# A change to a kernel

A Trainium2 kernel in raw Bass. Each change is traced through the code before it is run; then its result is given, and at the end why.

## The inputs

From the reference program:

~~~python
D_MODEL = 1024
BATCH = 1
SEQ = 256
DEPTH = 2
N_MEM = 256
HEAD_DIM = 64
EPS = 1e-6
MASK_VALUE = -1e9
LB_FLOOR = 1e-30
FOX_W = D_MODEL // 4
FOX_H = FOX_W // HEAD_DIM
FOX_BLOCK = 128
HG_W = D_MODEL // 4
HG_H = HG_W // HEAD_DIM
HG_K = HEAD_DIM
HG_V = HEAD_DIM
HG_CHUNK = 64
M2_W = D_MODEL // 2
M2_P = HEAD_DIM
M2_H = M2_W // M2_P
M2_G = 2
M2_N = 128
M2_CONV = 4
M2_CHUNK = 128
M2_CONV_CH = M2_W + 2 * M2_G * M2_N
D_MIX = FOX_W + HG_W + M2_W
IN_SPLITS = (FOX_W, FOX_W, FOX_W, FOX_H, HG_W, HG_W, HG_W, HG_W, M2_W, M2_CONV_CH, M2_H)
D_IN = 3 * FOX_W + FOX_H + 4 * HG_W + M2_W + M2_CONV_CH + M2_H
XA_H = 4
XA_D = D_MODEL // XA_H
D_FF = 128 * ((8 * D_MODEL // 3 + 127) // 128)
N_EXPERTS = 8
TOP_K = 2
MOE_BLOCK = 128
N_DENSE = (DEPTH + 1) // 2
N_MOE = DEPTH // 2
kernel_name = 'hybrid_fox_hgrn2_ssd_moe_trunk'
~~~

The reference program's inputs, by name, type and shape:

~~~text
x: float32 [1, 256, 1024]
mem: float32 [1, 256, 1024]
mix_norm_w: float32 [2, 1024]
w_in: float32 [2, 1024, 3340]
fox_f_bias: float32 [2, 4]
fox_norm_w: float32 [2, 256]
hg_lb_raw: float32 [2, 256]
hg_norm_w: float32 [2, 256]
m2_conv_w: float32 [2, 4, 1024]
m2_conv_b: float32 [2, 1024]
m2_dt_bias: float32 [2, 8]
m2_a_log: float32 [2, 8]
m2_d: float32 [2, 8]
m2_norm_w: float32 [2, 512]
w_out: float32 [2, 1024, 1024]
xa_norm_w: float32 [2, 1024]
xa_mem_norm_w: float32 [2, 1024]
xa_w_q: float32 [2, 1024, 1024]
xa_w_kv: float32 [2, 1024, 2048]
xa_w_o: float32 [2, 1024, 1024]
ffn_norm_w: float32 [2, 1024]
ffn_w1: float32 [1, 1024, 5632]
ffn_w2: float32 [1, 2816, 1024]
moe_router: float32 [1, 1024, 8]
moe_w1: float32 [1, 8, 1024, 5632]
moe_w2: float32 [1, 8, 2816, 1024]
final_norm_w: float32 [1024]
~~~

## The kernel

This version passes the check below. Parts that the changes do not touch are left out, as marked.

~~~python
from contextlib import ExitStack
import numpy as np
import concourse.bass as bass
from concourse import mybir
ALU = mybir.AluOpType
ACT = mybir.ActivationFunctionType
F32 = mybir.dt.float32
F32R = mybir.dt.float32r
U32 = mybir.dt.uint32
AX = mybir.AxisListType
P = 128
D = 1024
# ... lines 13 to 21 left out
EPS = 1e-6
# ... lines 23 to 67 left out
PROJ = (("gate_small", "R"), ("hq_hf", "T"), ("fq_fk", "T"), ("fv_hi", "R"), ("xbc0", "T"), ("xbc1", "T"),
        ("z", "R"), ("xk0", "T"), ("xk1", "T"), ("xv0", "R"), ("out0", "R"), ("out1", "R"), ("xv1", "R"),
        ("xq0", "T"), ("xq1", "T"), ("xo0", "R"), ("xo1", "R"))
PIDX = {name: i for i, (name, _) in enumerate(PROJ)}
PAIRS = {"out0": "out1", "xo0": "xo1"}
CHUNKS = [(a, c) for name, _ in PROJ if name not in PAIRS.values()
# ... lines 74 to 76 left out
assert len(PROJ) == LIN
_PER_LAYER = (("mix_w", 8), ("xa_w", 8), ("mem_w", 8), ("ffn_w", 8), ("out_w", 8), ("conv_w", 32), ("conv_b", 8),
# ... lines 79 to 96 left out
def constants():
# ... lines 98 to 102 left out
    parts = [np.eye(P, dtype=np.float32), np.full((P, 28), -0.5), np.broadcast_to(np.arange(P), (P, P)),
# ... lines 104 to 106 left out
    return np.concatenate([p.astype(np.float32) for p in parts], axis=1)
# ... lines 108 to 114 left out
def build(nc, x, mem, par, con, lvl, lin_w, ffn_w, out):
    groups = []
    for layer in range(DEPTH):
        groups += [(name, layer) for name, _ in PROJ]
# ... lines 119 to 125 left out
    def chunk0(layer, name=None):
        base = layer * (LIN_CHUNKS + FFN_CHUNKS)
        return base + (LIN_CHUNKS if name is None else CIDX[name, 0])
    def last_chunk(layer, name):
        return layer * (LIN_CHUNKS + FFN_CHUNKS) + CIDX[name, 1]
    MOE0 = chunk0(1)
# ... lines 132 to 134 left out
    with ExitStack() as ctx:
# ... lines 136 to 198 left out
        def par_(name, layer=None):
            a, b = PCOL[name if layer is None else (name, layer)]
            return params[:, a:b]
# ... lines 202 to 221 left out
        Ql = carve(14368, 2, 2 * S)
        Kl = carve(15392, 2, 2 * S)
# ... lines 224 to 291 left out
        ssq = small_(20)
# ... lines 293 to 340 left out
        ss_ready = sem("ss_ready")
# ... lines 342 to 499 left out
        def turn_no(layer, what):
            i = ("mix", "mem", "mixed", "xa", "ffn").index(what)
            return 24 * layer + 4 * i + (4 if layer and i else 0)
        def rows_no(layer, what):
            i = ("mix", "mem", "heads", "m2", "xa", "ffn").index(what)
# ... lines 505 to 507 left out
        def tile_bank(what, t, b):
            return 4 + b if t == 0 else b if what == "ffn" else 2 + b
# ... lines 510 to 513 left out
        def _(sp):
# ... lines 515 to 521 left out
            for layer in range(DEPTH):
                for c in range(LIN_CHUNKS):
                    load(chunk0(layer, PROJ[0][0]) + c, lin_w[layer * LIN_CHUNKS + c])
# ... lines 525 to 532 left out
                if layer == 0:
                    for c in range(FFN_CHUNKS):
                        load(chunk0(0) + c, ffn_w[0, c])
            sp.wait_ge(xa_o, 8)
            def load_experts(p):
                ids = {}
                for n, (kind, i, c) in enumerate(STREAM):
# ... lines 540 to 553 left out
                    sp.dma_start(xraw_slots[slot], ffn_w[1 + e, c]).then_inc(x_loaded[slot], 16)
# ... lines 555 to 569 left out
        def _(pool):
# ... lines 571 to 574 left out
            def root(cols):
                pool.wait_ge(ss_ready, roots[0] + 1)
                roots[0] += 1
                ss, rs = (v.rearrange("p (t c) -> p t c", c=10)[:, :, cols] for v in (ssq, rstd))
# ... lines 579 to 581 left out
            def root_rows():
                pool.wait_ge(ss_ready, roots[0] + 1)
                roots[0] += 1
                nc.gpsimd.tensor_tensor(rstd[:, 0:NT], ssq[:, 0:NT], const("minus_half")[:, 0:NT],
# ... lines 586 to 612 left out
            def root_tile(t):
                pool.wait_ge(ss_ready, roots[0] + 1)
                roots[0] += 1
                nc.gpsimd.tensor_tensor(rstd[:, t:t + 1], ssq[:, t:t + 1], const("minus_half")[:, 0:1],
# ... lines 617 to 637 left out
        def _(act):
            split, squares, squared_no = [0], [0], [0]
            def split_to(n):
                while split[0] <= min(n, MOE0 - 1):
                    m = split[0]
                    act.wait_ge(slot_loaded[m % RING], 16 * (m // RING + 1))
                    if m >= HRING:
                        act.wait_ge(w_used, m - HRING + 1)
                    c = slice(0, width(m))
                    nc.scalar.activation(whi[:, m % HRING, c], raw[:, m % RING, c], ACT.Copy).then_inc(hi_ready, 1)
                    split[0] += 1
            def after(name, layer):
                split_to(last_chunk(layer, name) + HRING)
            def mean_square(src, by_dve=True):
# ... lines 652 to 655 left out
                nc.scalar.activation(sq[:, 1, :], src[:, 1, :], ACT.Square, scale=D ** -0.5,
                                     accum_out=ssq[:, 1:2]).then_inc(sq_act, 1)
            def square_tile(t, c=slice(0, D)):
# ... lines 659 to 661 left out
                nc.scalar.activation(xn[:, t, c], h[:, t, c], ACT.Square, scale=D ** -0.5,
                                     accum_out=ssq[:, t:t + 1]).then_inc(sq_act, 1)
            act.wait_ge(x_in, 16)
            mean_square(h, False)
            def scaled_unit(t, root):
                act.wait_ge(rs_ready, root)
                nc.scalar.activation(xn[:, t, 0:P], const("ident"), ACT.Copy, scale=rstd[:, t:t + 1]).then_inc(xn_act, 1)
            def turn_out(no, dst, w, parts=range(4)):
                for b in parts:
# ... lines 671 to 676 left out
            def turn_out_tile(layer, what, w, t, parts=range(4)):
                for b in parts:
                    act.wait_ge(turned, turn_no(layer, what) + 4 * t + b + 1)
                    for i in range(2):
                        k = 2 * b + i
                        ins = nc.scalar.activation(xTh[:, k, t * P:(t + 1) * P],
                                                   pb[:, tile_bank(what, t, b), i * P:(i + 1) * P], ACT.Copy,
                                                   scale=w[:, k:k + 1])
                    ins.then_inc(xT_hi, 1)
# ... lines 686 to 693 left out
            def split_high(p, i):
                n = SPLIT[i]
                slot, count = landed(p, n)
                act.wait_ge(x_loaded[slot], count)
# ... lines 698 to 703 left out
            for layer in range(DEPTH):
                mix_w, gate0 = par_("mix_w", layer), chunk0(layer, PROJ[0][0])
# ... lines 706 to 714 left out
                else:
                    square_tile(0)
                    split_to(gate0 + 1)
                    turn_out_tile(layer, "mix", mix_w, 0, range(2))
                    square_tile(1)
                    turn_out_tile(layer, "mix", mix_w, 0, range(2, 4))
                    act.wait_ge(w_used, chunk0(0) + FFN_CHUNKS)
                    act.dma_start(memrows, mem.rearrange("b (t p) d -> p (b t) d", p=P)).then_inc(mem_in, 16)
                    split_to(gate0 + 2)
                    turn_out_tile(layer, "mix", mix_w, 1)
# ... lines 725 to 740 left out
                nc.scalar.activation(aexp, par_("a_log", layer), ACT.Exp)
# ... lines 742 to 752 left out
                turn_out(turn_no(layer, "mem"), memTh, par_("mem_w", layer))
# ... lines 754 to 784 left out
                def last_tap(i):
                    cw, cb = par_("conv_w", layer), par_("conv_b", layer)
# ... lines 787 to 795 left out
                split_to(chunk0(layer, "xbc1") + HRING)
# ... lines 797 to 817 left out
                split_to(chunk0(layer, "z") + HRING)
# ... lines 819 to 832 left out
                split_to(chunk0(layer, "xk1") + HRING)
                take("xk1", layer, (tiles(kX[:, 4:8, :]), 0, 512, ACT.Copy, 1.0, None))
                turn_out(turn_no(layer, "mixed"), xTh, par_("out_w", layer), range(2))
                take("xv0", layer, (vX[:, :, 0:512], 0, 512, ACT.Copy, 1.0, None))
                turn_out(turn_no(layer, "mixed"), xTh, par_("out_w", layer), range(2, 4))
# ... lines 838 to 840 left out
                split_to(chunk0(layer, "xv1") + HRING)
                turn_out(turn_no(layer, "xa"), xTh, par_("xa_w", layer))
                take("xv1", layer, (vX[:, :, 512:1024], 0, 512, ACT.Copy, 1.0, None))
                def queries(i, c):
                    act.wait_ge(w_used, last_chunk(layer, f"xq{i}") + c)
                    k = 4 * i + 2 * c
                    nc.scalar.activation(qX[:, k:k + 2, :].rearrange("p a s -> p (a s)"),
                                         pb[:, bank(f"xq{i}", layer) + c, :], ACT.Copy,
                                         scale=256 ** -0.5).then_inc(lin_act if c else q_half, 1)
                def softmax_exp(hd):
                    act.wait_ge(xa_max, 4 * layer + hd + 1)
                    for t in range(NT):
                        n = 2 * hd + t
                        ins = nc.scalar.activation(Px[:, n, :], pb[:, 4 + hd, t * S:(t + 1) * S], ACT.Exp,
                                                   bias=nmax[:, n:n + 1], accum_out=rsum[:, n:n + 1])
                    ins.then_inc(xa_p, 1)
                def weights_turned(hd):
                    act.wait_ge(xa_pt, 4 * layer + hd + 1)
                    nc.scalar.activation(PTx[:, hd, :, :].rearrange("p m s -> p (m s)"), pb[:, 4 + hd, :],
                                         ACT.Copy).then_inc(xa_pta, 1)
                def outputs_hi(i):
                    act.wait_ge(xa_o, 4 * layer + 2 * i + 2)
                    nc.scalar.activation(xTh[:, 4 * i:4 * i + 4, :],
                                         pb[:, 4 + 2 * i:6 + 2 * i, :].rearrange("p b (a s) -> p (b a) s", a=2),
                                         ACT.Copy).then_inc(xa_oh, 1)
                queries(0, 0)
                split_to(last_chunk(layer, "xq1") - 1)
                queries(0, 1)
                split_to(last_chunk(layer, "xq1") + 1)
                queries(1, 0)
                softmax_exp(0)
                softmax_exp(1)
                split_to(last_chunk(layer, "xq1") + 2)
                queries(1, 1)
                weights_turned(0)
                weights_turned(1)
                softmax_exp(2)
                softmax_exp(3)
                split_to(last_chunk(layer, "xq1") + 3)
                outputs_hi(0)
                outputs_hi(1)
                split_to(last_chunk(layer, "xo1") + 1)
                if layer == DEPTH - 1:
                    nc.scalar.activation(rank_before, const("before"), ACT.Copy)
                    nc.scalar.activation(rank_ones, const("ones"), ACT.Copy).then_inc(rank_tables, 1)
                    split_high(0, 0)
# ... lines 887 to 894 stand in the diff
                if layer == 0:
                    for j in range(NF // 2):
                        split_to(chunk0(0) + 2 * j + 1 + HRING)
                        act.wait_ge(w_used, chunk0(0) + 2 * j + 2)
                        if j:
                            act.wait_ge(summed_ok, j)
                        b = 4 - 4 * (j % 2)
                        nc.scalar.activation(with_low, pb[:, b:b + 4, S:2 * S], ACT.Copy).then_inc(with_low_out, 1)
                        act.wait_ge(summed_ok, j + 1)
                        nc.scalar.activation(silu[:, j % 2, :, :], summed.rearrange("p (i a) s -> p i a s", a=2)[:, :, 0, :],
                                             ACT.Silu).then_inc(silu_ready, 1)
                        act.wait_ge(g_ready, j + 1)
                        nc.scalar.activation(hTh[:, 2 * j:2 * j + 2, :], gated[:, j % 2, :, :],
                                             ACT.Copy).then_inc(hT_hi, 1)
                    split_to(chunk0(0) + FFN_CHUNKS - 3 + HRING)
            def rows_hi(t):
                act.wait_ge(rs_ready, 8 * (DEPTH - 1) + 6 + t)
                nc.scalar.activation(xnh[:, t, :], h[:, t, :], ACT.Copy, scale=rstd[:, t:t + 1]).then_inc(xn_hi, 1)
            def columns_of(t, k, n, b):
                src = pb[:, b, 0:n * P].rearrange("p (k s) -> p k s", k=n)
                nc.scalar.activation(hT[:, t, k:k + n, :], src, ACT.Copy).then_inc(hT_act, 1)
            act.wait_ge(h_turned, 1)
            columns_of(0, 0, 4, 4)
            rows_hi(0)
            split_high(0, 1)
            act.wait_ge(h_turned, 3)
            columns_of(1, 0, 4, 6)
            act.wait_ge(h_turned, 4)
            columns_of(1, 4, 2, 7)
            for t in range(NT):
                act.wait_ge(rt_cols, t + 1)
                nc.scalar.activation(lgT[0:NE, t * P:(t + 1) * P], pb[0:NE, 4 + 2 * t, 0:P], ACT.Copy).then_inc(rt_copied, 1)
            rows_hi(1)
            split_high(0, 2)
            def experts(p):
                w = par_("ffn_w", 1)
                done = [HRING if p == 0 else HOMES]
                def splits_through(n):
                    while done[0] < NSPLIT and (done[0] < HOMES or SPLIT[done[0] - HOMES] <= n):
                        split_high(p, done[0])
                        done[0] += 1
                def first_hi_of(kind):
                    for r in (range(4) if kind == "H" else (4,)):
# ... lines 938 to 1044 left out
            for half in range(2):
                c = slice(half * 512, (half + 1) * 512)
                for t in range(NT):
                    act.wait_ge(last_added, more * 4 + (2 * half + t + 1))
                    i = 2 * half + t
                    ins = nc.scalar.activation(squared[:, t, c], h[:, t, c], ACT.Square,
                                               scale=D ** -0.5, accum_out=ssq[:, i:i + 1])
            ins.then_inc(sq_act, 1)
            act.wait_ge(fin_weighted, 1)
            act.wait_ge(rs_ready, 8 * DEPTH)
            nc.scalar.activation(xn[:, 1, 0:WEIGHTED], xn[:, 1, 0:WEIGHTED], ACT.Copy,
                                 scale=rstd[:, 1:2]).then_inc(fin_act, 1)
        @block.tensor
        def _(pe):
            ident = const("ident")
            upto, after, before, ones = const("upto"), const("after"), const("before"), const("ones")
            ones_after = consts[:, CCOL["ones"][0]:CCOL["ones"][0] + 2 * P]
            upto_ones = consts[:, CCOL["upto"][0]:CCOL["upto"][0] + 2 * P]
            pe.wait_ge(warm_ready, 1)
            for i in range(WARM):
                nc.tensor.matmul(pb[:, 2, 0:S], mT[:, 0, 0:P].bitcast(F32), mT[:, 0, 0:S].bitcast(F32), start=True, stop=True)
            pe.wait_ge(first_in, 32)
            def turn(no, rows, parts=range(4)):
                if rows == rows_no(0, "mix") and 0 in parts:
                    pe.wait_ge(xn_half, 1)
                else:
                    pe.wait_ge(xn_ready, rows + 1)
                for b in parts:
                    for i in range(2):
                        k = 2 * b + i
                        for t in range(NT):
                            mm = nc.tensor.transpose(pb[:, turn_bank(no, b), i * S + t * P:i * S + (t + 1) * P],
                                                     xn[:, t, k * P:(k + 1) * P], ident)
                    mm.then_inc(turned, 1)
            def turn_tile(layer, what, t):
                for b in range(4):
                    if what == "mix" and t and b >= 2:
                        pe.wait_ge(xT_lo, turn_no(layer, what) + b - 1)
                    for i in range(2):
                        k = 2 * b + i
                        mm = nc.tensor.matmul(pb[:, tile_bank(what, t, b), i * P:(i + 1) * P],
                                              h[:, t, k * P:(k + 1) * P], xn[:, t, 0:P], start=True, stop=True)
                    mm.then_inc(turned, 1)
            def turn_rows(t, blocks, b):
                for i, k in enumerate(blocks):
                    mm = nc.tensor.transpose(pb[:, b, i * P:(i + 1) * P], h[:, t, k * P:(k + 1) * P], ident)
                mm.then_inc(h_turned, 1)
            def split_product(o, lhs, rhs, first, last):
                (lh, ll), (rh, rl) = lhs, rhs
                nc.tensor.matmul(o, lh, rh, start=first, stop=False)
                nc.tensor.matmul(o, lh, rl, start=False, stop=False)
                return nc.tensor.matmul(o, ll, rh, start=False, stop=last)
# ... lines 1097 to 1103 stand in the diff
                if t == 0:
                    pe.wait_ge(lo_ready, n + 1)
                w = [part.rearrange("p (k m) -> p k m", k=KT // 2) for part in parts(n)]
                for kk in range(KT // 2):
                    k = c * (KT // 2) + kk
                    if norm:
                        columns_ready(layer, norm, k, t)
                    mm = split_product(pb[:, bank(name, layer) + t, 0:width(n) // (KT // 2)], [part[:, k, t * P:(t + 1) * P] for part in act_in],
                                       [part[:, kk, :] for part in w], k == 0, k == KT - 1)
                if t == NT - 1:
                    mm.then_inc(w_used, 1)
                return mm
            def project(name, layer, act_in, chunks=(0, 1), norm=None):
                g = GI[name, layer]
                prev = groups[g - 2]
                if 0 in chunks and g >= 2 and prev[0] != "w1":
                    pe.wait_ge(lin_dve if by_dve(prev) else lin_act, evac_count(prev))
                b = bank(name, layer)
                for c in chunks:
                    n = layer * (LIN_CHUNKS + FFN_CHUNKS) + CIDX[name, c]
                    pe.wait_ge(lo_ready, n + 1)
                    if PROJ[PIDX[name]][1] == "T":
                        w = [part.rearrange("p (k m) -> p k m", k=KT) for part in parts(n)]
                        for i in range(2):
                            for k in range(KT):
                                if norm and c == 0 and i == 0:
                                    columns_ready(layer, norm, k)
                                mm = split_product(pb[:, b + c, i * S:(i + 1) * S],
                                                   [part[:, k, i * P:(i + 1) * P] for part in w],
                                                   [part[:, k, :] for part in act_in], k == 0, k == KT - 1)
                    else:
                        w = [part.rearrange("p (k m) -> p k m", k=KT // 2) for part in parts(n)]
                        for t in range(NT):
                            for kk in range(KT // 2):
                                k = c * (KT // 2) + kk
                                if norm and t == 0:
                                    columns_ready(layer, norm, k)
                                mm = split_product(pb[:, b + t, 0:width(n) // (KT // 2)],
                                                   [part[:, k, t * P:(t + 1) * P] for part in act_in],
                                                   [part[:, kk, :] for part in w], k == 0, k == KT - 1)
                    mm.then_inc(w_used, 1)
            X, M = (xTh, xTl), (memTh, memTl)
            for layer in range(DEPTH):
# ... lines 1147 to 1197 left out
                    nc.tensor.matmul(o[:, 0:P], Wm[:, 0, rnd, :], const("after"), start=True, stop=True)
# ... lines 1199 to 1214 left out
                for lv in range(NL):
# ... lines 1216 to 1221 left out
                    Q = (hqT.rearrange("p a s -> p (a s)") if lv == 0 else Ql[:, lv % 2, :])
                    K = (hk if lv == 0 else Kl[:, lv % 2, :])
# ... lines 1224 to 1357 left out
                turn_tile(layer, "ffn", 0)
                pe.wait_ge(xn_ready, rows_no(layer, "ffn") + 1)
                turn_tile(layer, "ffn", 1)
                if layer == 0:
                    for j in range(NF // 2):
# ... lines 1363 to 1365 left out
                        for i in range(2):
                            n = chunk0(0) + 2 * j + i
                            pe.wait_ge(lo_ready, n + 1)
                            w = [part.rearrange("p (k m) -> p k m", k=KT) for part in parts(n)]
                            for half in range(2):
                                for k in range(KT):
                                    if j + i + half == 0:
                                        columns_ready(0, "ffn", k, 1)
# ... lines 1374 to 1381 left out
                    def second_product(c, t):
                        n = chunk0(0) + W1_CHUNKS + c
# ... lines 1384 to 1388 left out
                        w = [part.rearrange("p (k m) -> p k m", k=2) for part in parts(n)]
# ... lines 1390 to 1447 left out
            def experts(p):
# ... lines 1449 to 1508 left out
                def ready(n):
# ... lines 1510 to 1512 left out
                    slot, count = landed(p, n)
                    pe.wait_ge(x_loaded[slot], count)
# ... lines 1515 to 1670 left out
        def _(dve):
# ... lines 1672 to 1677 left out
            def split_to(n):
                while split[0] <= min(n, MOE0 - 1):
                    m = split[0]
                    dve.wait_ge(hi_ready, m + 1)
                    c = slice(0, width(m))
                    V.tensor_tensor(wlo[:, m % RING, c], raw[:, m % RING, c], whi[:, m % HRING, c].bitcast(F32),
                                    ALU.subtract).then_inc(lo_ready, 1)
                    split[0] += 1
            def after(name, layer):
                split_to(last_chunk(layer, name) + HRING)
            norms, squares = [0], [0]
            def root():
                norms[0] += 1
                dve.wait_ge(rs_ready, norms[0])
            def rstd_of(src):
                link(V.scalar_tensor_tensor(out=sq[:, 0, :], in0=src[:, 0, :], scalar=1.0 / D, in1=src[:, 0, :],
                                            op0=ALU.mult, op1=ALU.mult, accum_out=ssq[:, 0:1]))
                squares[0] += 1
                dve.wait_ge(sq_act, squares[0])
                V.tensor_scalar(ssq[:, 0:NT], ssq[:, 0:NT], EPS, None, ALU.add).then_inc(ss_ready, 1)
# ... lines 1698 to 1701 left out
                    ins = V.tensor_scalar(xn[:, t, :], src[:, t, :], rstd[:, t:t + 1], None, ALU.mult)
                ins.then_inc(xn_ready, 1)
            def turn_out(no, hi, lo, w, parts=range(4)):
                for b in parts:
                    dve.wait_ge(xT_hi, no + b + 1)
                    for i in range(2):
                        k = 2 * b + i
                        ins = V.scalar_tensor_tensor(out=lo[:, k, :], in0=pb[:, turn_bank(no, b), i * S:(i + 1) * S],
                                                     scalar=w[:, k:k + 1], in1=hi[:, k, :].bitcast(F32),
                                                     op0=ALU.mult, op1=ALU.subtract)
                    ins.then_inc(xT_lo, 1)
            def turn_out_tile(layer, what, w, t, parts=range(4)):
                for b in parts:
                    dve.wait_ge(xT_hi, turn_no(layer, what) + 4 * t + b + 1)
                    for i in range(2):
                        k = 2 * b + i
                        c = slice(t * P, (t + 1) * P)
                        ins = V.scalar_tensor_tensor(out=xTl[:, k, c],
                                                     in0=pb[:, tile_bank(what, t, b), i * P:(i + 1) * P],
                                                     scalar=w[:, k:k + 1], in1=xTh[:, k, c].bitcast(F32),
                                                     op0=ALU.mult, op1=ALU.subtract)
                    ins.then_inc(xT_lo, 1)
            def square_tile1(c, at):
                link(V.scalar_tensor_tensor(out=xn[:, 1, c], in0=h[:, 1, c], scalar=1.0 / D, in1=h[:, 1, c],
                                            op0=ALU.mult, op1=ALU.mult, accum_out=ssq[:, at:at + 1]))
            def squares_of_tile():
                squares[0] += 1
                dve.wait_ge(sq_act, squares[0])
            def scaled_unit(t):
                root()
                V.tensor_scalar(xn[:, t, 0:P], const("ident"), rstd[:, t:t + 1], None, ALU.mult).then_inc(xn_ready, 1)
            def bc(ap, n):
                return ap.unsqueeze(2).to_broadcast([P, ap.shape[1], n])
            def split_low(p, i):
                n = SPLIT[i]
                slot = landed(p, n)[0]
                dve.wait_ge(hi_ready, split_no(p, n) + 1)
                V.tensor_tensor(xlo_slots[slot], xraw_slots[slot], high_home(p, n).bitcast(F32),
                                ALU.subtract).then_inc(lo_ready, 1)
            def add_rows(name, layer, half):
                projected(dve, name, layer)
                b = bank(name, layer)
                for t in (1, 0):
# ... lines 1745 to 1750 stand in the diff
            for half in range(2):
                c = slice(half * 512, (half + 1) * 512)
                for t in range(NT):
                    ins = V.tensor_scalar(xn[:, t, c], h[:, t, c], rstd[:, t:t + 1], None, ALU.mult)
                ins.then_inc((xn_half, xn_ready)[half], 1)
            for layer in range(DEPTH):
                mix_w, gate0 = par_("mix_w", layer), chunk0(layer, PROJ[0][0])
                if layer == 0:
                    split_to(gate0)
                    turn_out(turn_no(layer, "mix"), xTh, xTl, mix_w, range(2))
                    rawlb = par_("lb_raw")
                    link(V.tensor_tensor(lb_s, rawlb[:, 0:2], rawlb[:, 2:4], ALU.max))
                    for l in range(DEPTH):
                        ins = V.tensor_tensor(lbe[:, 2 * l:2 * l + 2], rawlb[:, 2 * l:2 * l + 2], lb_s, ALU.subtract)
                    ins.then_inc(lbx_ready, 1)
                    split_to(gate0 + 1)
                    turn_out(turn_no(layer, "mix"), xTh, xTl, mix_w, range(2, 4))
                    split_to(gate0 + 2)
                    dve.wait_ge(lbx_ready, 2)
                    link(V.tensor_tensor(lb_s, lbe[:, 0:2], lbe[:, 2:4], ALU.add))
                    link(V.reciprocal(lb_s, lb_s))
                    for l in range(DEPTH):
                        ins = V.tensor_tensor(lbe[:, 2 * l:2 * l + 2], lbe[:, 2 * l:2 * l + 2], lb_s, ALU.mult)
                    link(ins)
                    V.tensor_tensor(lb[:, 0:2], lbe[:, 0:2], lbe[:, 0:2], ALU.subtract)
                    link(V.tensor_tensor(lb[:, 2:4], lbe[:, 0:2], lbe[:, 2:4], ALU.add))
                    link(V.tensor_tensor(lb[:, 2:4], lb[:, 2:4], lbe[:, 0:2], ALU.subtract))
                    V.tensor_scalar(lb1m, lb, -1.0, 1.0, ALU.mult, ALU.add)
                    link(V.tensor_scalar(lbfl, lb, FLOOR, None, ALU.max))
                else:
                    turn_out_tile(layer, "mix", mix_w, 0, range(2))
                    split_to(gate0 + 1)
                    squares_of_tile()
                    V.tensor_scalar(ssq[:, 1:2], ssq[:, 1:2], EPS, None, ALU.add).then_inc(ss_ready, 1)
                    turn_out_tile(layer, "mix", mix_w, 0, range(2, 4))
                    scaled_unit(1)
                    turn_out_tile(layer, "mix", mix_w, 1)
                split_to(gate0 + HRING)
                dve.wait_ge(mem_in, 16 * (layer + 1))
                normalise(memrows)
                if layer == 0:
                    dve.wait_ge(tables_in, 32)
# ... lines 1793 to 1801 stand in the diff
                    V.scalar_tensor_tensor(out=X12[:, t, 0:4], in0=raw12[:, t, 0:4], scalar=-1.0,
                                           in1=par_("fox_b", layer), op0=ALU.mult, op1=ALU.subtract)
                    ins = V.tensor_tensor(X12[:, t, 4:12], raw12[:, t, 4:12], par_("dt_b", layer), ALU.add)
                link(ins)
                V.scalar_tensor_tensor(out=AX12, in0=X12, scalar=-1.0, in1=X12, op0=ALU.mult,
                                       op1=ALU.max).then_inc(x12_ready, 1)
                after("hq_hf", layer)
                cw, cb = par_("conv_w", layer), par_("conv_b", layer)
                def convolve(half):
                    dve.wait_ge(lin_act, evac_count((f"xbc{half}", layer)))
                    dve.wait_ge(conv_tap, 2 * layer + half + 1)
                    for tap in (2, 1, 0):
                        for c in range(4 * half, 4 * half + 4):
                            if tap < 2:
                                dve.wait_ge(dve_c, chain[0] - 3)
                            ins = V.scalar_tensor_tensor(out=xcv[:, c, :], in0=xraw[:, c, tap:tap + S],
                                                         scalar=cw[:, 4 * c + tap:4 * c + tap + 1],
                                                         in1=xcv[:, c, :], op0=ALU.mult, op1=ALU.add)
                            chain[0] += 1
                            if half == 1 and tap == 0 and c == 7:
                                chain[0] -= 1
                                ins.then_inc(conv_ready, 1)
                            else:
                                ins.then_inc(dve_c, 1)
                dve.wait_ge(e12_ready, layer + 1)
                link(V.tensor_scalar(Z12, EX12, 2.0, None, ALU.add))
                link(V.reciprocal(Z12, Z12))
                link(V.tensor_tensor(Z12, Z12, EX12, ALU.mult))
                link(V.tensor_tensor(ZZ12, Z12, Z12, ALU.mult))
                link(V.tensor_scalar(PO12, ZZ12, 1.0 / 15, None, ALU.mult))
                for d in (13, 11, 9, 7, 5, 3):
                    link(V.scalar_tensor_tensor(out=PO12, in0=PO12, scalar=1.0 / d, in1=ZZ12, op0=ALU.add, op1=ALU.mult))
                link(V.scalar_tensor_tensor(out=PO12, in0=PO12, scalar=1.0, in1=Z12, op0=ALU.add, op1=ALU.mult))
                link(V.tensor_scalar(X12, X12, 0.0, None, ALU.max))
                link(V.scalar_tensor_tensor(out=SP12, in0=PO12, scalar=2.0, in1=X12, op0=ALU.mult, op1=ALU.add))
                for t in range(NT):
                    V.tensor_scalar(A12[:, t, 0:4], SP12[:, t, 0:4], -1.0, None, ALU.mult)
                    ins = V.scalar_tensor_tensor(out=A12[:, t, 4:12], in0=SP12[:, t, 4:12], scalar=-1.0, in1=aexp,
                                                 op0=ALU.mult, op1=ALU.mult)
                link(ins)
                link(V.memset(Wf, 0.0))
                for odd in range(2):
                    V.tensor_copy(Wf[:, :, :, 64 - 64 * odd], SP12[:, :, odd:FOX_H:2])
                    ins = V.tensor_copy(Wf[:, :, :, 96 - 64 * odd], A12[:, :, odd:FOX_H:2])
                ins.then_inc(fox_w, 1)
                after("fq_fk", layer)
                turn_out(turn_no(layer, "mem"), memTh, memTl, par_("mem_w", layer))
# ... lines 1849 to 1893 left out
                split_to(chunk0(layer, "xbc1") + HRING)
# ... lines 1895 to 1899 left out
                def operands(lv):
# ... lines 1901 to 1907 left out
                    V.tensor_tensor(part(Ql[:, lv % 2, :], 1), part(hq, 1), part(e, 1), ALU.mult)
                    V.tensor_tensor(part(Kl[:, lv % 2, :], 0), part(hk, 0), part(e, 0), ALU.mult).then_inc(hg_qk, 1)
# ... lines 1910 to 1932 left out
                split_to(chunk0(layer, "z") + HRING)
# ... lines 1934 to 1941 left out
                ss = ssq.rearrange("p (t c) -> p t c", c=10)
# ... lines 1943 to 1948 left out
                V.tensor_scalar(ss[:, :, 0:8], ss[:, :, 0:8], 1.0 / DH, EPS, ALU.mult, ALU.add).then_inc(ss_ready, 1)
# ... lines 1950 to 1973 left out
                for t in range(NT):
                    ins = V.tensor_tensor(by_heads(ytmp, t), by_heads(xs, t), bc(par_("m2_d", layer), DH), ALU.mult)
                link(ins)
                split_to(chunk0(layer, "xk1") + HRING)
# ... lines 1978 to 1983 left out
                V.tensor_scalar(ss[:, :, 8:10], ss[:, :, 8:10], 1.0 / 256, EPS, ALU.mult, ALU.add).then_inc(ss_ready, 1)
                turn_out(turn_no(layer, "mixed"), xTh, xTl, par_("out_w", layer), range(2))
# ... lines 1986 to 1992 left out
                turn_out(turn_no(layer, "mixed"), xTh, xTl, par_("out_w", layer), range(2, 4))
                split_to(chunk0(layer, "out0") + HRING)
# ... lines 1995 to 2000 left out
                split_to(chunk0(layer, "xv1") + HRING)
                turn_out(turn_no(layer, "xa"), xTh, xTl, par_("xa_w", layer))
                after("xv1", layer)
                def softmax_max(hd):
                    dve.wait_ge(xa_lg, 4 * layer + hd + 1)
                    V.tensor_reduce(nmax[:, 2 * hd:2 * hd + 2],
                                    pb[:, 4 + hd, :].rearrange("p (t m) -> p t m", t=NT), AX.X,
                                    ALU.max, negate=True).then_inc(xa_max, 1)
                def softmax_scale(hd):
                    c = slice(2 * hd, 2 * hd + 2)
                    dve.wait_ge(xa_p, 4 * layer + hd + 1)
                    link(V.reciprocal(rinv[:, c], rsum[:, c]))
                    V.tensor_tensor(Px[:, c, :], Px[:, c, :], bc(rinv[:, c], S), ALU.mult).then_inc(xa_pn, 1)
                def weights_turned(hd):
                    dve.wait_ge(xa_pt, 4 * layer + hd + 1)
                    V.tensor_copy(PTx[:, hd, :, :].rearrange("p m s -> p (m s)"), pb[:, 4 + hd, :]).then_inc(xa_ptd, 1)
                def outputs_lo(i):
                    dve.wait_ge(xa_oh, 2 * layer + i + 1)
                    V.tensor_tensor(xTl[:, 4 * i:4 * i + 4, :],
                                    pb[:, 4 + 2 * i:6 + 2 * i, :].rearrange("p b (a s) -> p (b a) s", a=2),
                                    xTh[:, 4 * i:4 * i + 4, :].bitcast(F32), ALU.subtract).then_inc(xa_ol, 1)
                split_to(last_chunk(layer, "xq1") + 1)
                softmax_max(0)
                softmax_max(1)
                softmax_scale(0)
                softmax_scale(1)
                split_to(last_chunk(layer, "xq1") + 2)
                softmax_max(2)
                softmax_scale(2)
                softmax_max(3)
                weights_turned(2)
                softmax_scale(3)
                weights_turned(3)
                outputs_lo(0)
                after("xq1", layer)
                outputs_lo(1)
                split_to(chunk0(layer, "xo0") + HRING)
                split_to(last_chunk(layer, "xo1") + 1)
                if layer == DEPTH - 1:
                    V.memset(keys, -1.0)
                    split_low(0, 0)
                def add_tile(t, half):
                    hh = h[:, t, half * 512:(half + 1) * 512]
                    return V.tensor_tensor(hh, hh, pb[:, bank(f"xo{half}", layer) + t, :], ALU.add)
                dve.wait_ge(tile0_done, 2 * layer + 1)
                add_tile(0, 0)
# ... lines 2047 to 2059 stand in the diff
                square_tile1(slice(512, D), 3)
                V.scalar_tensor_tensor(out=ssq[:, 1:2], in0=ssq[:, 2:3], scalar=EPS, in1=ssq[:, 3:4], op0=ALU.add,
# ... lines 2062 to 2071 stand in the diff
                        split_to(chunk0(0) + 2 * j + 1 + HRING)
                        dve.wait_ge(with_low_out, j + 1)
                        b = 4 - 4 * (j % 2)
                        V.tensor_tensor(summed, with_low, pb[:, b:b + 4, 0:S], ALU.add).then_inc(summed_ok, 1)
                        dve.wait_ge(summed_ok, j + 1)
                        dve.wait_ge(silu_ready, j + 1)
                        V.tensor_tensor(gated[:, j % 2, :, :], silu[:, j % 2, :, :],
                                        summed.rearrange("p (i a) s -> p i a s", a=2)[:, :, 1, :],
                                        ALU.mult).then_inc(g_ready, 1)
                        dve.wait_ge(g_ready, j + 1)
                        dve.wait_ge(hT_hi, j + 1)
                        V.tensor_tensor(hTl[:, 2 * j:2 * j + 2, :], gated[:, j % 2, :, :],
                                        hTh[:, 2 * j:2 * j + 2, :].bitcast(F32), ALU.subtract).then_inc(hT_lo, 1)
                    split_to(chunk0(0) + FFN_CHUNKS - 3 + HRING)
                    def add_tile(t):
                        hh = h[:, t, :].rearrange("p (n c) -> p n c", c=512)
                        return V.tensor_tensor(hh, hh, pb[:, 2 * t:2 * t + 2, :], ALU.add)
                    dve.wait_ge(tile0_done, 2)
                    add_tile(0).then_inc(rows_ready, 1)
# ... lines 2091 to 2096 stand in the diff
                dve.wait_ge(xn_hi, t + 1)
                V.scalar_tensor_tensor(out=xnl[:, t, c], in0=h[:, t, c], scalar=rstd[:, t:t + 1],
                                       in1=xnh[:, t, c].bitcast(F32), op0=ALU.mult, op1=ALU.subtract).then_inc(xn_lo, 1)
            iota8 = const("iota")[:, 0:NE]
            def highest_two(t):
                dve.wait_ge(rt_lg, t + 1)
                link(V.tensor_copy(lg[:, t, :], pb[:, 4 + 2 * t, P:P + NE]))
                link(V.max(top8[:, t, :], lg[:, t, :]))
                link(V.max_index(idx8[:, t, :].bitcast(U32), top8[:, t, :], lg[:, t, :]))
                link(V.tensor_copy(idxf[:, t, :], idx8[:, t, :].bitcast(U32)))
                V.tensor_scalar(oh[:, t, :], iota8, idxf[:, t, 0:1], None, ALU.is_equal)
                link(V.tensor_scalar(lg[:, t, :], iota8, idxf[:, t, 1:2], None, ALU.is_equal))
            last = DEPTH - 1
            squares_of_tile()
            V.tensor_scalar(ssq[:, 0:1], ssq[:, 0:1], EPS, None, ALU.add).then_inc(ss_ready, 1)
            projected(dve, "xo0", last)
            add_tile(1, 0).then_inc(lin_dve, 1)
            dve.wait_ge(lin_dve, evac_count(("xo0", last)))
            square_tile1(slice(0, 512), 2)
            dve.wait_ge(h_turned, 2)
            V.tensor_copy(hT[:, 0, 4:KT, :], pb[:, 5, :].rearrange("p (k s) -> p k s", k=4)).then_inc(hT_dve, 1)
            rows_lo(0)
            projected(dve, "xo1", last)
            add_tile(1, 1).then_inc(lin_dve, 1)
            dve.wait_ge(lin_dve, evac_count(("xo1", last)))
            square_tile1(slice(512, D), 3)
            V.scalar_tensor_tensor(out=ssq[:, 1:2], in0=ssq[:, 2:3], scalar=EPS, in1=ssq[:, 3:4], op0=ALU.add,
                                   op1=ALU.add).then_inc(ss_ready, 1)
            norms[0] += 2
            dve.wait_ge(h_turned, 5)
            V.tensor_copy(hT[:, 1, 6:KT, :],
                          pb[:, 5, 0:2 * P].rearrange("p (k s) -> p k s", k=2)).then_inc(hT_dve, 1)
            highest_two(0)
            highest_two(1)
            V.tensor_tensor(routed_r, oh, lg, ALU.add).then_inc(rt_sum, 1)
            rows_lo(1, slice(0, 512))
            link(V.tensor_tensor(routed, oh, lg, ALU.add))
            link(V.tensor_scalar(routed, routed, -4.0 * S, 4.0 * S, ALU.mult, ALU.add))
            dve.wait_ge(rt_rank, 1)
            link(V.tensor_tensor(pos, routed, pb[:, 2, 0:NT * NE].rearrange("p (t e) -> p t e", e=NE), ALU.add))
            def select_full(scalars):
                for t in range(NT):
                    ins = V.tensor_scalar(sel[:, t, 0:P], const("iota"), scalars[t], None, ALU.is_equal)
# ... lines 2140 to 2151 left out
            def first_lo_of(p, kind):
                w = par_("ffn_w", 1)
# ... lines 2154 to 2210 left out
            def experts(p):
                w = par_("ffn_w", 1)
# ... lines 2213 to 2334 left out
            final_w = par_("final_w")
# ... lines 2336 to 2339 left out
            V.scalar_tensor_tensor(out=ssq[:, 0:2], in0=ssq[:, 0:2], scalar=EPS, in1=ssq[:, 2:4], op0=ALU.add,
                                   op1=ALU.add).then_inc(ss_ready, 1)
# ... lines 2342 to 2345 left out
def kernel(**inputs):
# ... lines 2347 to 2370 left out
    for l in range(DEPTH):
        w_in = a["w_in"][l]
        cut = np.cumsum([0, 256, 256, 256, FOX_H, 256, 256, 256, 256, 512, 1024, M2_H])
# ... lines 2374 to 2381 left out
        halves = {name: projection(w[name], form) for name, form in PROJ}
# ... lines 2383 to 2391 left out
    ffn = np.stack([swiglu(a["ffn_w1"][0], a["ffn_w2"][0], False)] +
                   [swiglu(a["moe_w1"][0, e], a["moe_w2"][0, e], True) for e in range(NE)])
    arrays = {"x": a["x"], "mem": a["mem"], "par": par, "con": constants(), "lvl": level_masks(), "lin_w": lin,
              "ffn_w": ffn}
# ... lines 2396 to 2406 left out
~~~

## The check

Each version is built for the chip and then run in the instruction-level simulator with its race detector on. The run must end, and the outputs must be finite and agree with the reference within bounds. A version can fail by a data race, a semaphore race, a deadlock, NaN or inf, wrong values, a read of memory that it has not written, or a refusal by the build. The simulator fills memory that was never written with NaN and refuses most reads of bytes that still belong to an earlier tile. The race detector takes semaphore waits and drains, with what follows from them, as order. Queue order serves between TensorE's matmuls and transposes, except in the row-tile case below; on another engine it does not order a compute instruction's write after an earlier compute instruction's read, whatever the distance. It also counts as data races, when nothing orders them, two engines on one PSUM bank and 32-partition quadrant, reads included; two matmuls from different row tiles of one tiling mode into one bank and quadrant; and two Pool instructions in which different Q7 cores both read or both write the same 16 partitions, the cores being counted from each operand's start partition. A wait on an engine's compute instruction covers its earlier compute instructions. Most reads of SBUF or PSUM bytes last written under another tensor's name are refused, padding included.

## Change 1, to the kernel above

~~~diff
--- before.py
+++ after.py
@@ -887,8 +887,8 @@
                 square_tile(0)
                 if layer == DEPTH - 1:
                     break
+                scaled_unit(0, 8 * layer + 6)
                 split_to(last_chunk(layer, "xo1") + 2)
-                scaled_unit(0, 8 * layer + 6)
                 for t in range(NT):
                     turn_out_tile(layer, "ffn", par_("ffn_w", layer), t)
                 after("xo1", layer)
@@ -1097,7 +1097,7 @@
             def parts(n):
                 return whi[:, n % HRING, 0:width(n)], wlo[:, n % RING, 0:width(n)]
             def columns_ready(layer, what, k, t=0):
-                count = 2 * (k // 2) + 2 if what == "ffn" else 4 * t + k // 2 + 1
+                count = (4, 6, 7, 8)[k // 2] if what == "ffn" else 4 * t + k // 2 + 1
                 pe.wait_ge(xT_lo, turn_no(layer, what) + count)
             def rows_product(name, layer, act_in, c, t, norm=None):
                 n = layer * (LIN_CHUNKS + FFN_CHUNKS) + CIDX[name, c]
@@ -1745,6 +1745,8 @@
                     hh = h[:, t, half * 512:(half + 1) * 512]
                     V.tensor_tensor(hh, hh, pb[:, b + t, :], ALU.add).then_inc(lin_dve if t == 0 else (
                         rows_ready if half else half0_added), 1)
+            V.memset(Ql, 0.0)
+            V.memset(Kl, 0.0)
             dve.wait_ge(x_in, 16)
             rstd_of(h)
             root()
@@ -1793,9 +1795,6 @@
                     V.tensor_tensor(router_w, par_("router").rearrange("p (k e) -> p k e", e=NE),
                                     bc(par_("ffn_w", 1), NE), ALU.mult).then_inc(router_scaled, 1)
                 V.memset(xraw[:, :, 0:3], 0.0)
-                if layer == 0:
-                    V.memset(Ql, 0.0)
-                    V.memset(Kl, 0.0)
                 after("gate_small", layer)
                 dve.wait_ge(lin_act, evac_count(("gate_small", layer)))
                 for t in range(NT):
@@ -2047,13 +2046,13 @@
                 add_tile(0, 1).then_inc(rows_ready, 1)
                 if layer == DEPTH - 1:
                     break
+                squares_of_tile()
+                V.tensor_scalar(ssq[:, 0:1], ssq[:, 0:1], EPS, None, ALU.add).then_inc(ss_ready, 1)
+                norms[0] += 1
                 projected(dve, "xo0", layer)
                 add_tile(1, 0).then_inc(lin_dve, 1)
                 dve.wait_ge(lin_dve, evac_count(("xo0", layer)))
                 square_tile1(slice(0, 512), 2)
-                squares_of_tile()
-                V.tensor_scalar(ssq[:, 0:1], ssq[:, 0:1], EPS, None, ALU.add).then_inc(ss_ready, 1)
-                norms[0] += 1
                 projected(dve, "xo1", layer)
                 add_tile(1, 1).then_inc(lin_dve, 1)
                 dve.wait_ge(lin_dve, evac_count(("xo1", layer)))
@@ -2062,10 +2061,8 @@
                                        op1=ALU.add).then_inc(ss_ready, 1)
                 turn_out_tile(layer, "ffn", par_("ffn_w", layer), 0, range(1))
                 scaled_unit(1)
-                for b in range(4):
-                    turn_out_tile(layer, "ffn", par_("ffn_w", layer), 1, (b,))
-                    if b < 3:
-                        turn_out_tile(layer, "ffn", par_("ffn_w", layer), 0, (b + 1,))
+                for t, parts in ((0, (1, 2)), (1, (0,)), (0, (3,)), (1, (1, 2, 3))):
+                    turn_out_tile(layer, "ffn", par_("ffn_w", layer), t, parts)
                 after("xo1", layer)
                 if layer == 0:
                     for j in range(NF // 2):
@@ -2091,6 +2088,7 @@
                     squares_of_tile()
                     V.tensor_scalar(ssq[:, 0:1], ssq[:, 0:1], EPS, None, ALU.add).then_inc(ss_ready, 1)
                     scaled_unit(0)
+                    split_to(chunk0(1) + 1)
                     dve.wait_ge(w_used, chunk0(0) + FFN_CHUNKS)
                     add_tile(1).then_inc(rows_ready, 1)
             def rows_lo(t, c=slice(0, D)):
~~~

### Trace

1. The hunks, in order.
 - ACT, layer 0 tail: `scaled_unit(0, 8 * layer + 6)` moves ahead of `split_to(last_chunk(layer, "xo1") + 2)`. Touches `rs_ready`, `xn[:, 0, 0:P]`, `xn_act`, `hi_ready`.
 - PE `columns_ready`: the "ffn" count on `xT_lo` becomes `(4, 6, 7, 8)[k // 2]`.
 - DVE start: memsets of `Ql` and `Kl` are added before `dve.wait_ge(x_in, 16)`.
 - DVE layer 0: the same memsets are removed from after the `xraw` memset.
 - DVE layer 0 after xo: `squares_of_tile()`, the EPS add to `ssq[:, 0:1]` with `ss_ready`, and `norms[0] += 1` move ahead of `projected(dve, "xo0", layer)`.
 - DVE ffn turn: the order of the (t, b) parts changes (banks 0 to 7, `xTl`, `xT_lo`).
 - DVE, end of the layer 0 FFN: `split_to(chunk0(1) + 1)` is added before the wait on `w_used` and `add_tile(1)`. Touches `hi_ready`, `wlo`, `lo_ready`.

2. ACT hunk. Does `scaled_unit(0, 6)` wait on something that now needs the later split? It waits for `rs_ready` >= 6, which Pool's `root_tile` raises after `ss_ready`. DVE raises `ss_ready` after `squares_of_tile()`, which needs `sq_act` from `square_tile(0)`, earlier on ACT. DVE reaches that point after `dve.wait_ge(tile0_done, 2 * layer + 1)`, `add_tile(0, 0)` and `add_tile(0, 1)`. The xo chunks PE needs were split before by `split_to(last_chunk(layer, "xo1") + 1)` on both engines. No cycle here.

3. The count table. DVE order for ffn is now t0b0, then t0b1, t0b2, t1b0, t0b3, t1b1, t1b2, t1b3, at increments 1 to 8. Both tiles of block 0 are ready at 4, block 1 at 6, block 2 at 7, block 3 at 8. The table `(4, 6, 7, 8)` matches. For layer 0 `turn_no(0, "ffn")` is 16, so the waits are 20, 22, 23 and 24, and layer 1 starts at 24. ACT produces `xT_hi` as t0 b0..3, then t1 b0..3; DVE waits 16 + 4t + b + 1, so t1b0 waits 21, which ACT reaches without any of the reordered DVE work. The table is right.

4. PSUM in that reorder. w1 with j = 0 uses banks 4 to 7 (`b = 4 - 4 * (j % 2)`), and tile 0 was turned there (`4 + b`). Could PE write bank 7 while DVE still reads t0b3? By the `"p (i a) s"` view, i = 0, half = 0 is bank 4, whose DVE read is increment 1; its first matmul waits 4. Other banks come after all k of that half, hence after count 8. Nothing collides.

5. The moved root. The EPS add reads `ssq[:, 0:1]` after `sq_act`; `square_tile1` writes `ssq[:, 2:3]` and `xn[:, 1, ...]`, disjoint from ACT's `xn[:, 0, ...]`. The order of the two `ss_ready` increments is as before, so `scaled_unit(1)` still calls `root()` with the same count. What does PE lose? `xn_act` no longer implies that `add_tile(1, 0)` has read its bank. `tile_bank("ffn", 0, b)` is banks 4 to 7; the definition of `bank` is left out, though the alternation `groups[g - 2]` and the attention use of `4 + hd` fit projections in banks 0 to 3. Tile 1's turn waits for `xn_ready`, after both adds. No fault is shown.

6. The memsets. `Ql = carve(14368, 2, 2 * S)` and `Kl` at 15392 are pieces of a shared area. Does anything use those bytes between the start and the old place, such as the first `memrows` or the warm-up's `mT`? The other `carve` lines are left out, so an overlap is not shown. The consumer side is unaffected: `operands` writes parts of `Ql` and `Kl` later on DVE and signals `hg_qk`, which covers the earlier memsets.

7. The added `split_to(chunk0(1) + 1)`. What index is it?
   `chunk0(layer, name=None)` returns `base + (LIN_CHUNKS if name is None else CIDX[name, 0])`. Without a name it is the base of the layer's FFN chunks, as `chunk0(0) + c` with `ffn_w[0, c]` confirms. So `chunk0(1)` is not layer 1's first projection; `MOE0 = chunk0(1)`. Layer 1's first projection is `gate0 = chunk0(1, PROJ[0][0])`, which is LIN_CHUNKS + FFN_CHUNKS.
   The loop is `while split[0] <= min(n, MOE0 - 1)`, so n = MOE0 + 1 is cut to MOE0 - 1: DVE tries to split every remaining projection chunk of layer 1, through gate0 + LIN_CHUNKS - 1.

8. Can DVE get through it? Each trip does `dve.wait_ge(hi_ready, m + 1)`. On ACT the high half of m needs `act.wait_ge(w_used, m - HRING + 1)`.
   ACT ends layer 0 at `split_to(chunk0(0) + FFN_CHUNKS - 3 + HRING)`, which is gate0 + HRING - 3. In layer 1 it runs `square_tile(0)`, `split_to(gate0 + 1)`, `turn_out_tile(... range(2))`, then `square_tile(1)`. The wait inside `square_tile` is left out, but the sum of squares needs the finished `h[:, 1]`, which `add_tile(1).then_inc(rows_ready, 1)` writes, after the new split on DVE.
   Even if ACT ran ahead without that wait, its next step is `turn_out_tile(layer, "mix", mix_w, 0, range(2, 4))`, and later splits need `w_used` past gate0, from layer 1's products on PE. Those call `pe.wait_ge(xT_lo, ...)` through `columns_ready` for "mix", and `xT_lo` for layer 1 is raised by DVE's `turn_out_tile(layer, "mix", ...)`, again behind the new split.

9. Could HRING be so large that all of layer 1 is already split? That needs gate0 + HRING - 3 >= gate0 + LIN_CHUNKS - 1, so HRING >= LIN_CHUNKS + 2. There are 17 projections; an R chunk of a 512-column projection is (KT/2) x 512 = 2048 columns, and a T chunk is KT x 256 = 2048. At 4 bytes that is 8 KiB per partition and slot. The paired names and two chunks per name give some 34 chunks, and 36 slots of `whi` alone would take 288 KiB. The Trainium skill's SBUF page gives 224 KiB active per partition. HRING is therefore smaller and the wait cannot already be met.
   The intended bound looks like layer 1's gate chunk plus 1, which step 8's ACT order would supply: `split_to(gate0 + 1)` comes before ACT's dependence on `add_tile(1)`. The name argument is missing.

10. The cycle: DVE waits for `hi_ready` of a chunk well inside layer 1; ACT cannot split it until PE frees a slot by `w_used`; PE cannot run layer 1's products without `xT_lo` from DVE; and DVE has neither added tile 1 nor turned out anything for layer 1. None of these depends on timing.

11. Weighing. The count table, the part order, the earlier root and the earlier `scaled_unit` hold. The memset move is open only where layout lines are left out, and would be a matter of possible overlap. The added split is certain on every schedule: it asks for chunks up to MOE0 - 1 before the work that lets those chunks enter the ring. The forecast is a deadlock at the end of layer 0's FFN, with DVE stopped on `hi_ready`.

Verdict before the run: it deadlocks (chance of passing: 3 in 100).

### Result

The version deadlocked.

~~~text
DeadlockException: Deadlock detected!
simulate(): machine quiescent with 59 timeline(s) still parked — deadlock:
  core 0 I-18868: parked on SemWait { wait: SyncWait { sync_type: semaphore, id: 104, ant_name: Some("hi_ready"), wait_mode: sem_ge_imm, wait_value: Some(70), wait_reg: None }, receive_overhead_ns: 7 }
  core 0 I-231: parked on SemWait { wait: SyncWait { sync_type: semaphore, id: 106, ant_name: Some("w_used"), wait_mode: sem_ge_imm, wait_value: Some(68), wait_reg: None }, receive_overhead_ns: 0 }
  core 0 I-3421: parked on SemWait { wait: SyncWait { sync_type: semaphore, id: 125, ant_name: Some("ss_ready"), wait_mode: sem_ge_imm, wait_value: Some(9), wait_reg: None }, receive_overhead_ns: 35 }
[cut]
~~~

## Trying a fix

Steps 7 to 10 found it: the parked `hi_ready` wait for 70 is DVE's, inside `split_to(chunk0(1) + 1)`, and Pool's `ss_ready` 9 is the tile 1 root behind it. The text is cut. The repair must name layer 1's first projection, as `gate0` does.

~~~diff
--- before.py
+++ after.py
@@ -2089,5 +2089,5 @@
                     V.tensor_scalar(ssq[:, 0:1], ssq[:, 0:1], EPS, None, ALU.add).then_inc(ss_ready, 1)
                     scaled_unit(0)
-                    split_to(chunk0(1) + 1)
+                    split_to(chunk0(1, PROJ[0][0]) + 1)
                     dve.wait_ge(w_used, chunk0(0) + FFN_CHUNKS)
                     add_tile(1).then_inc(rows_ready, 1)
~~~

The bound becomes `gate0 + 1`, which ACT splits before `square_tile(1)`; its `w_used` needs end with layer 0's FFN, which DVE already awaited there without a cycle. Later chunks stay behind tile 1's add. The remaining risk is the moved memsets: a start-up user of those bytes could overlap. A pass is likely. Chance of passing: 88 in 100.

The patched version passed the check.

The pass confirms that the split's bound was the fault. The patched version was not run on a chip. The patch cures it: DVE still splits ahead of its `w_used` wait, now through `gate0 + 1`, and no part of the change is given up. The forecast's "`w_used` needs end with layer 0's FFN" leaned on the left-out `HRING`. The moved memsets passed in company, so they are not proven alone.

## Why change 1 failed

The rule comes from the code: a wait must not stand ahead of work that its producer needs. ACT's `split_to(gate0 + 1)` stands before its `square_tile(1)`, so DVE may ask for that much and no more ahead of `add_tile(1)`. Before the change, DVE had no split at this place and added tile 1 before it split any further. The semaphore cycle would hang a chip too (not run).

The trace in hindsight. The forecast was right, by steps 7 and 8: the missing name and DVE's own later work.

Step 10 is false in "a chunk well inside layer 1": the wait for 70 is for chunk 69. With two chunks for each of 17 projections (inferred) and 33 FFN chunks, layer 1 starts at 67, so 69 is its third. Its "ACT cannot split it until PE frees a slot by `w_used`" rested on the left-out `HRING`. In printed order ACT's `split_to(gate0 + 2)` already stands behind `square_tile(1)`, so program order is likely enough; the wait inside `square_tile` is left out.

Step 5 on `bank`, step 8 on that wait and, in "later splits need `w_used` past gate0", on `HRING`, and step 9 on the ring size leaned on left-out lines. The memset doubt of step 6 is settled for the check: the patched version keeps that move.

To carry over. When a change makes one engine run a split loop further ahead, evaluate the index helper with its default arguments, and check that the producing engine can reach that count without anything queued behind the new call.
